# A change to a kernel

A Trainium2 kernel in raw Bass. Each change is traced through the code before it is run; then its result is given, and at the end why.

## The inputs

From the reference program:

~~~python
D_MODEL = 1024
BATCH = 1
SEQ = 512
DEPTH = 2
MEM_LEN = 256
EPS = 1e-6
SSM_HEADS = 16
SSM_HEAD_DIM = 64
D_SSM = SSM_HEADS * SSM_HEAD_DIM
SSM_GROUPS = 4
SSM_STATE = 128
SSM_CONV = 4
SSM_CHUNK = 128
CONV_CH = D_SSM + 2 * SSM_GROUPS * SSM_STATE
MLA_HEADS = 16
QK_NOPE = 64
QK_ROPE = 32
V_DIM = 64
Q_LORA = 384
KV_LORA = 256
D_ATTN = MLA_HEADS * V_DIM
ROPE_THETA = 10000.0
Q_BLOCK = 128
D_MIX = D_SSM + D_ATTN
_O1 = D_SSM
_O2 = _O1 + CONV_CH
_O3 = _O2 + SSM_HEADS
_O4 = _O3 + Q_LORA
_O5 = _O4 + KV_LORA
D_IN = _O5 + QK_ROPE
IN_SPLITS = (_O1, _O2, _O3, _O4, _O5)
MEM_HEADS = 4
MEM_HEAD_DIM = D_MODEL // MEM_HEADS
D_FF = 2816
FFN_CONV = 3
CTX_LEN = 256
GRID_W = 64
N_MIXERS = 3
HEAD_DIM = 64
N_HEADS = D_MODEL // HEAD_DIM
N_KV_HEADS = max(1, N_HEADS // 4)
NA_WIN_H = 8
NA_WIN_W = 16
NA_QCOLS = 16
NA_KCOLS = NA_QCOLS + NA_WIN_W
SWA_RADIUS = 128
D_FF_2 = ((8 * D_MODEL // 3 + 127) // 128) * 128
CONV_W = 3
RMS_EPS = 1e-6
NEG_INF = -1e30
def setup_inputs(seed=0):
    out = dict(first_inputs(seed))
    for name, value in second_inputs(seed + 1).items():
        if name != "x":
            out[name + "_2"] = value
    return out
def setup_inputs(seed=0):
    import zlib
    import numpy as np
    out = dict(_drawn_inputs(seed))
    spreads = {}
    factors = {'ssm_norm': 3.758,
     'q_norm': 4.401,
     'attn_out_norm': 3.351,
     'norm_mem_q': 8.0,
     'norm_mem_kv': 8.0,
     'norm_ffn': 3.464,
     'ffn_conv_b': 3.363,
     'g_attn_2': 8.0,
     'g_ffn_2': 6.501,
     'na_g_q_2': 8.0,
     'na_g_k_2': 8.0,
     'na_rpb_2': 6.698,
     'swa_g_q_2': 8.0,
     'swa_g_k_2': 8.0,
     'swa_sink_2': 8.0,
     'ffn_conv_b_2': 6.983}
    for name, (base, spread) in spreads.items():
        noise = np.random.default_rng([zlib.crc32(name.encode()), seed]).standard_normal(out[name].shape)
        drawn = base * np.exp(spread * noise) if base else spread * noise
        out[name] = jnp.asarray(drawn.astype(out[name].dtype))
    for name, factor in factors.items():
        out[name] = (out[name] * factor).astype(out[name].dtype)
    return out
~~~

## The kernel

This version passes the check below. Parts that the changes do not touch are left out, as marked.

~~~python
from contextlib import ExitStack
import numpy as np
import concourse.bass as bass
from concourse import mybir
F32 = mybir.dt.float32
F32R = mybir.dt.float32r
I32 = mybir.dt.int32
ALU = mybir.AluOpType
ACT = mybir.ActivationFunctionType
AX = mybir.AxisListType
P = 128
SEQ, CTX, DM = 512, 256, 1024
LAYERS = 2
KD = DM // P
QB = SEQ // P
EPS = 1e-6
SSM_HEADS, SSM_DIM, GROUPS, STATE = 16, 64, 4, 128
PER_GROUP = SSM_HEADS // GROUPS
XBC = (SSM_HEADS * SSM_DIM + 2 * GROUPS * STATE) // P
TAPS = 4
NOPE, ROPE, VD = 64, 32, 64
QL, KVL = 384 // P, 256 // P
MLA_HEADS, PAIRS = 16, 8
MEM = 256
MEM_HEADS = 4
FF = 2816 // P
FTAPS = 3
HEADS, HD, KV_HEADS = 16, 64, 4
KV_CHUNKS = KV_HEADS * HD // P
GRID_W, WIN_H, WIN_W = 64, 8, 16
NEG = -1e30
THETA = 10000.0
RING = 4
TILE = 1024
# ... lines 35 to 60 left out
class Linear:
    def __init__(self, key, tile0, split0, chunk0, n_m, n_k):
        self.tile0, self.split0, self.chunk0, self.n_m, self.n_k = tile0, split0, chunk0, n_m, abs(n_k)
        self.split = key[0] not in WHOLE
        self.per_m = -(-n_k // 8) if n_k else 1
        self.tiles = n_m * self.per_m if n_k >= 0 else 2 * self.n_k // 2
        self.done = tile0 + self.tiles
        self.pairs = n_k < 0
        self.bank = KV_CHUNKS if key == ("kc", 1) else 0
        self.used, self.used0 = ("tile_used", split0) if self.split else ("raw_used", tile0)
def place_linears():
    at, tile, split, chunk = {}, 0, 0, 0
    for key, n_m, n_k in linears():
# ... lines 74 to 80 left out
def columns():
    at, n = {}, 0
    def add(name, k):
        nonlocal n
        at[name] = n
# ... lines 86 to 88 left out
                        ("q_norm", QL), ("kv_norm", KVL), ("attn_norm", KD), ("mq_norm", KD), ("mkv_norm", KD),
                        ("ffn_norm", KD), ("fconv_w", FTAPS * 2 * FF), ("fconv_b", 2 * FF), ("dt_bias", 1),
                        ("a_log", 1), ("b_mod", 6 * KD), ("g_attn", KD), ("g_ffn", KD), ("gq", 1), ("gk", 1),
                        ("f2conv_w", FTAPS * 2 * FF), ("f2conv_b", 2 * FF)):
            add((name, l), k)
# ... lines 94 to 100 stand in the diff
FOLD_AT = SIN_AT + SEQ
SQUARE = 32
SELECT_AT = FOLD_AT + 2 * P - SQUARE
N_CONST = SELECT_AT + SSM_HEADS
MLA_SCALE = (NOPE + ROPE) ** -0.5
def build(nc, a_stream, a_x, a_mem, a_ctx, a_pos, a_cols, a_const, a_bias, a_mod, a_out):
    L, n_tiles = place_linears()
    COL, n_cols = columns()
    with ExitStack() as stack:
        place = {}
        def sb(name, shape, dt=F32):
            place[name] = nc.sbuf_base
            return stack.enter_context(nc.sbuf_tensor(name, shape, dt))
# ... lines 114 to 126 left out
        rstd = sb("rstd", [P, SEQ])
        lines = sb("lines", [P, 5, SEQ])
        rope_q, rope_kc, rope_ks, var, std = (lines[:, i, :] for i in range(5))
        quarters = sb("quarters", [P, 4, SEQ])
        prob, probT = quarters[:, 0:2, :], quarters[:, 2:4, :]
        ARENA = 23040
        arena = sb("arena", [P, ARENA])
        assert all(place[name] % LINE == 0 for name in ("ring", "x", "h", "ctx", "hc", "sq", "conv", "rstd", "lines", "quarters", "arena"))
        const = sb("const", [P, N_CONST])
        cols = sb("cols", [P, n_cols])
        mod = sb("mod", [P, LAYERS, 6 * KD, 2])
        gain = sb("gain", [P, LAYERS, 2, KD, 2])
        cond = sb("cond", [P, KD, 2])
        nmax = sb("nmax", [P, 4])
        psum_of = sb("psum_of", [P, 4])
        inv_of = sb("inv_of", [P, 4])
        top2 = sb("top2", [P, 2, 2])
        sum2 = sb("sum2", [P, 2, 2])
# ... lines 145 to 150 stand in the diff
        pair_of_ones = sb("pair_of_ones", [P, KD, 2])
        root_t = sb("root_t", [P, QB])
        var_t = sb("var_t", [P, QB])
        inv_t = sb("inv_t", [P, 2, QB])
        decay_a = sb("decay_a", [16, 1])
        nsink = sb("nsink", [P, HEADS])
# ... lines 157 to 159 left out
        conv_parts, const_parts = rounded("conv", [P, 4, SEQ]), rounded("const", [P, N_CONST])
        ps = stack.enter_context(nc.psum_tensor("ps", [P, 8, 512], F32))
        psf = ps[:, :, :].rearrange("p b n -> p (b n)")
        def cut(at, *shape, of=arena):
            n = int(np.prod(shape))
            assert at + n <= ARENA
            v = of[:, at:at + n]
            return v if len(shape) == 1 else v.rearrange(
                "p (" + " ".join("abc"[:len(shape)]) + ") -> p " + " ".join("abc"[:len(shape)]),
                **{k: s for k, s in zip("abc", shape)})
        def cut_parts(at, *shape):
            return cut(at, *shape, of=arena_parts)
        def K(name):
            return const[:, CONST_AT[name]:CONST_AT[name] + P]
        def col(key, i=0):
            return cols[:, bass.ds(COL[key] + i, 1)] if not isinstance(i, int) else cols[:, COL[key] + i:COL[key] + i + 1]
        ident, ones = K("ident"), K("ones")
        eye_r, anti_r = (const_parts[:, CONST_AT[name]:CONST_AT[name] + P] for name in ("eye", "anti"))
# ... lines 178 to 220 left out
        o_high, oc_high, z_high, z_rest = cut_parts(0, KD, SEQ), cut_parts(16384, KD, CTX), cut_parts(4096, KD, SEQ), cut_parts(8192, KD, SEQ)
# ... lines 222 to 227 left out
        q2 = cut(0, KD, SEQ)
        k2 = cut(4096, KD, SEQ + CTX)
        v2 = cut(10240, 6, DM)
        v2_swa = cut(7168, 6, KV_HEADS * HD)
        qc2 = cut(16384, KD, CTX)
        v2_shifted = nc.alloc_sbuf_tensor_at("v2_shifted", [P, 3, DM], F32, offset=place["rstd"])
# ... lines 234 to 239 stand in the diff
        for name in ("mem_in", "pos_in", "cols_in", "const_in", "tables_in", "ctx_in", "stored", "tile_used", "lin_free",
                     "sq_ready", "sq_added", "norm_mm", "mixed", "squared_gain", "final_done", "turned_sum", "spread", "var_ready", "std_ready", "newton", "rstd_ready", "normed", "modded",
                     "conv_base", "conv_tap", "xbc_ready", "silu_ready", "glu_ready",
                     "h_half", "h_ready", "raw_half", "raw_used", "tile_half", "half_ready", "rest_ready", "gh_ready", "g_ready", "ang", "trig", "rope_done", "kpe_mul", "kpe_ready", "q_proj", "q_evac", "k_evac", "v_evac", "o_evac",
                     "mla_inv", "mla_pn", "sc_done", "biased", "max_raw", "nm_ready", "p_done", "ri_ready", "pn_done", "pt_done",
                     "pt_ready", "pv_done", "dt_a", "dt_d", "tcol", "xs_t", "xd_evac", "xd2_ready", "b_t", "b_evac", "cb_done",
# ... lines 246 to 252 stand in the diff
        bias_in = [sem(f"bias_in{i}") for i in range(2)]
        mod_landed = [sem(f"mod_landed{i}") for i in range(MOD_TILES)]
        x_in = [sem(f"x_in{k}") for k in range(KD)]
        def wait(eng, name, value):
            if not isinstance(value, int) or value > 0:
                eng.wait_ge(S[name] if isinstance(name, str) else name, value)
# ... lines 259 to 269 left out
        class Norm:
            def __init__(self, n_chunks, width, features, exact=False, bank=4, pooled=False, tail=1, halves=True, turned=None, columns=1, slots=conv, late=False):
                self.i = len(norms)
                self.n, self.w, self.features, self.exact, self.bank = n_chunks, width, features, exact, bank
                self.columns, self.slots = columns, slots
                self.squares = 0 if not columns else n_chunks - 1 if pooled else n_chunks
                self.adds = n_chunks if pooled else max(0, n_chunks - tail - 1) if columns else 0
                self.tail = 0 if pooled else tail
                self.sums = 1 + self.tail if columns else 0
                self.halves = halves
                self.turned = turned
                self.turned0 = sum(m.turned is not None for m in norms)
                self.counted = columns < 2 and not late
                self.normed0 = sum(m.n * m.counted for m in norms)
                self.half0 = sum(m.n for m in norms if m.halves)
                self.sq0 = sum(m.squares for m in norms)
                self.add0 = sum(m.adds for m in norms)
                self.mm0 = sum(m.sums for m in norms)
                self.exact0 = sum(m.exact for m in norms)
                self.done = self.normed0 + n_chunks
                norms.append(self)
# ... lines 291 to 303 left out
        class Unscaled:
            def __init__(self, n, gain_of, high, rest):
                self.at, self.scaled, self.gain_of, self.high, self.rest = n * KD, n // 2 * 2, gain_of, high, rest
# ... lines 307 to 311 left out
        def pre_rest_dve(dve, pre, chunks):
            for k in chunks:
                dve.wait_ge(S["pre_high"], pre.at + k + 1)
                dve.scalar_tensor_tensor(out=pre.rest[k], in0=x[:, k, :], scalar=pre.gain_of(k), in1=pre.high[k].bitcast(F32),
                                         op0=ALU.mult, op1=ALU.subtract).then_inc(S["pre_rest"], 1)
# ... lines 317 to 375 left out
        def root_act(act, nm):
# ... lines 377 to 381 left out
            total, root, half_var, _ = nm.stats()
            act.activation(root, total, ACT.Sqrt, bias=col("eps"), scale=1.0 / nm.features).then_inc(S["std_ready"], 1)
# ... lines 384 to 390 left out
        def inverse_dve(dve, nm, spread=True, summed=False):
            total, t, half_var, r = nm.stats()
# ... lines 393 to 427 left out
        def split_dve(dve, nm, src, gain_of, high, rest, shift=None, moved=None, chunks=None, before=None, inverse=True, last=True):
# ... lines 429 to 435 left out
            def leave(k):
                dve.wait_ge(S["half_ready"], nm.half0 + k + 1)
                to, top = rest(k), high(k).bitcast(F32)
                if moved:
                    ins = dve.tensor_tensor(to, moved(k), top, ALU.subtract)
                elif shift:
                    ins = dve.scalar_tensor_tensor(out=to, in0=slot(nm, k), scalar=shift(k), in1=top, op0=ALU.add,
                                                   op1=ALU.subtract)
                else:
                    ins = dve.tensor_tensor(to, slot(nm, k), top, ALU.subtract)
# ... lines 446 to 687 left out
        def rows_pe(pe, lin, lhs, n_tok, width, ready=lambda k: (), hook={}, after=None, bank=0):
            per = TILE // width
            for t in range(lin.tiles):
# ... lines 691 to 695 left out
                for kk in range(per):
# ... lines 697 to 699 left out
                    part = slice(kk * width, (kk + 1) * width)
# ... lines 701 to 731 left out
            def __init__(self, n, u0, units):
                self.n, self.u0, self.units = n, u0, units
                self.scores, self.turned = (4 * 512, 5 * 512), (6 * 512, 7 * 512)
                self.prob, self.probT = prob, probT
# ... lines 736 to 743 left out
        def heads_of(a):
            return slice(a * HD, (a + 1) * HD)
        def att_pe(pe, A, p, half, par, first, last, fill={}):
            def scores(un, u0, n):
                wait(pe, "p_done", u0 + (n - 1))
                for name, value in un.get("ready", ()):
                    wait(pe, name, value)
                for (lo, hi) in un["keys"]:
                    for c, (q_op, k_op) in enumerate(un["qk"]):
                        mm = pe.matmul(psf[:, A.scores[n % 2] + lo:A.scores[n % 2] + hi], q_op, k_op(lo, hi),
                                       start=c == 0, stop=c == len(un["qk"]) - 1)
                mm.then_inc(S["sc_done"], 1)
# ... lines 756 to 805 left out
                    dve.tensor_tensor(part, part, add, ALU.add).then_inc(S["biased"], 1)
                if un["add"]:
                    dve.wait_ge(S["biased"], un["biased"])
                dve.tensor_reduce(nmax[:, c], sc, AX.X, ALU.max, negate=True).then_inc(S["nm_ready"], 1)
# ... lines 810 to 854 left out
        MLA_UNITS, MEM_UNITS, NA_UNITS, SWA_UNITS = 2 * QB, MEM_HEADS * QB, QB + CTX // P, QB
# ... lines 856 to 858 left out
        U_NA = LAYERS * per_layer
        U_SWA = U_NA + PAIRS * NA_UNITS
# ... lines 861 to 863 left out
        INV_NA = LAYERS * MEM_UNITS
        INV_SWA = INV_NA + PAIRS * NA_UNITS
        inv_wide = cut(22528, 2, P)
        class MlaUnit:
            def __init__(self, l, p, n):
                self.b, self.a, self.par = n // 2, n % 2, p % 2
                self.u = p * MLA_UNITS + n
                self.at = U_MLA[l] + self.u
                self.head = l * MLA_HEADS + 2 * p + self.a
                self.pair = l * PAIRS + p
                self.w = (self.b + 1) * P
                self.biased = B_MLA[l] + self.u + 1
                self.scores = ps[:, 3 + self.u % 3, 0:self.w]
                self.turned = ps[:, 6 + self.u % 2, 0:self.w]
                self.prob = conv[:, self.u % 4, 0:self.w]
                self.probT = quarters[:, self.u % 4, 0:self.w]
                self.c = slice(self.u % 4, self.u % 4 + 1)
# ... lines 881 to 971 left out
            def scores(un):
                wait(pe, "p_done", un.at - 2 if un.u >= 3 else first)
                if un.b == 0:
                    pe.wait_ge(S["q_evac"], un.head + 1)
                    pe.wait_ge(S["k_evac"], un.pair + 1)
                s = 2 * un.par + un.a
                pe.matmul(un.scores, qT[:, s, un.b * P:un.w], kT[:, s, 0:un.w], start=True, stop=True).then_inc(S["sc_done"], 1)
# ... lines 979 to 1053 left out
                dve.tensor_tensor(edge, edge, K("causal"), ALU.add).then_inc(S["biased"], 1)
                dve.wait_ge(S["biased"], un.biased)
                dve.tensor_reduce(nmax[:, un.c], un.scores, AX.X, ALU.max, negate=True).then_inc(S["nm_ready"], 1)
# ... lines 1057 to 1509 left out
        at = 0
# ... lines 1511 to 1515 left out
        for key in (("up2", 0), ("upc", 0), ("up2", 1)):
# ... lines 1517 to 1582 left out
        D_AT, at = {}, 0
        for key in (("down", 0), ("down", 1), ("down2", 0), ("downc", 0), ("down2", 1)):
# ... lines 1585 to 1587 left out
        def down_pe(pe, key, width, ready, hook={}, last_bank=()):
# ... lines 1589 to 1630 left out
        def down_act(act, key, pair0, width, then={}, inputs_first=False):
# ... lines 1632 to 1641 left out
        def down_dve(dve, key, to, width, gate=None, then={}, split=False, first={}):
            lin = L[key]
            def add(half):
                for m in range(4 * half, 4 * half + 4):
                    if gate is None:
                        ins = dve.tensor_tensor(to[:, m, :], to[:, m, :], ps[:, m, :width], ALU.add)
                    else:
                        ins = dve.scalar_tensor_tensor(out=to[:, m, :], in0=ps[:, m, :width], scalar=gate(m), in1=to[:, m, :],
# ... lines 1650 to 1666 left out
        def down_pool(pool, key, then={}, inputs=None):
# ... lines 1668 to 1677 left out
        def residual_dve(dve, lin, to, width, gate=None, then=None, half=None, banks=None):
            def op(i, j, m):
                of = ps[:, banks[m] if banks else j, :width]
                if gate is None:
                    ins = dve.tensor_tensor(to[:, m, :], to[:, m, :], of, ALU.add)
                else:
                    ins = dve.scalar_tensor_tensor(out=to[:, m, :], in0=of, scalar=gate(m), in1=to[:, m, :],
# ... lines 1685 to 1690 left out
        STEPS = 4 * MOD_TILES
# ... lines 1692 to 1698 left out
        def mod_tile_dve(dve, l, g, j):
            at = group_at(l, g)
            dve.wait_ge(mod_landed[j], at * 16 + 16)
            for kk in range(2):
                for v in range(2):
                    n, k = 4 * j + 2 * kk + v, 2 * j + kk
                    part, last = mod_tile[j][:, kk, :], n >= STEPS - 2
# ... lines 1706 to 1732 left out
        def mod_add_dve(dve, l):
            dve.wait_ge(S["mod_summed"], l + 1)
            bias = cols[:, COL["b_mod", l]:COL["b_mod", l] + 6 * KD].rearrange("p (g q) -> p g q", q=4)
# ... lines 1736 to 1773 left out
        def copy_act(act, lin, to, width, func=ACT.Copy, scale=1.0, then={}, skip=0):
# ... lines 1775 to 1789 left out
            dve.tensor_tensor(to, of_, top.bitcast(F32), ALU.subtract).then_inc(S["o_rest"], 1)
        def out_tile(n):
            return n // 8 * 4 + n % 4, n % 8 >= 4
        def out_pe(pe, l, hook={}):
# ... lines 1794 to 1808 left out
            for k in range(KD):
                pe.wait_ge(S["o_rest"], O_OUT[l] + k + 1)
# ... lines 1811 to 1825 left out
        def out_residual_dve(dve, l, to, tiles, then={}):
# ... lines 1827 to 1844 left out
        def z_split_dve(dve, l, *chunks):
            for k in chunks:
# ... lines 1847 to 1849 left out
                dve.scalar_tensor_tensor(out=z_rest[:, k, :], in0=z[:, k, :], scalar=col(("ssm_norm", l), k), in1=z_high[:, k, :].bitcast(F32),
                                         op0=ALU.mult, op1=ALU.subtract).then_inc(S["z_rest"], 1)
        def mem_pass(l):
            def units(p, half, par):
                out = []
                for hd in range(MEM_HEADS):
                    for b in range(QB):
                        qs = slice(b * P, (b + 1) * P)
# ... lines 1858 to 1866 left out
        def mem_dve(dve, l):
            def out(hd):
                at = 2 * (hd % 2)
                dve.wait_ge(S["mo_high"], l * MEM_HEADS + hd + 1)
                dve.tensor_tensor(h_parts[:, 2 * hd:2 * hd + 2, :], ps[:, at:at + 2, :], o_high[:, 2 * hd:2 * hd + 2, :].bitcast(F32),
                                  ALU.subtract).then_inc(S["mo_evac"], 1)
            att_dve(dve, mem_pass(l), 0, 0, 0, True, True, {QB * hd + 7: lambda hd=hd: out(hd) for hd in range(MEM_HEADS - 1)})
            out(MEM_HEADS - 1)
        def mem_act(act, l):
            def out(hd):
                act.wait_ge(S["pv_done"], U_MEM[l] + (hd + 1) * QB)
                at = 2 * (hd % 2)
                act.activation(o_high[:, 2 * hd:2 * hd + 2, :], ps[:, at:at + 2, :], ACT.Copy).then_inc(S["mo_high"], 1)
            att_act(act, mem_pass(l), 0, 0, 0, True, True, {QB * hd + 6: lambda hd=hd: out(hd) for hd in range(MEM_HEADS - 1)})
            out(MEM_HEADS - 1)
        N = []
        for l in range(LAYERS):
            N.append(dict(mix=Norm(KD, SEQ, DM, True, bank=5, tail=4 if l else 0, turned=4), q=Norm(QL, SEQ, QL * P, True, halves=False),
                          kv=Norm(KVL, SEQ, KVL * P, True, bank=5, halves=False),
# ... lines 1886 to 1891 left out
        N2.append(dict(a=Norm(KD, SEQ, DM, bank=6, turned=4, slots=sq), ac=Norm(KD, CTX, DM, bank=6, tail=4), f=Norm(KD, SEQ, DM, turned=4)))
# ... lines 1893 to 1902 left out
        QK_AT, at = {}, 0
        for key in (("qc", 0), ("kc", 0), ("q", 0), ("k", 0), ("q", 1), ("k", 1), ("kc", 1)):
# ... lines 1905 to 1908 left out
        def head_squares(eng, key, width, i, j):
            to, m = sq_parts[:, j, :width], i * 4 + j
            eng.wait_ge(S["qsq_ready"], QK_AT[key] + m + 1)
            eng.tensor_tensor(to, sq[:, j, :width], conv_parts[:, j, :width].bitcast(F32), ALU.subtract).then_inc(S["qsq_split"], 1)
        def qk_pe(pe, key, rhs, width, ready=lambda k: (), also=None, after=None, midway=None, finish=True):
# ... lines 1914 to 1929 left out
        def qk_act(act, key, width, scaled, behind_first=None):
            q0 = QK_AT[key]
            scale, bias = (1.0, "hd_eps") if scaled else (1.0 / HD, "eps")
            def op(i, j, m):
                if not (isinstance(i, int) and i == 0):
                    act.wait_ge(S["qsq_mm"], q0 + i * 4 + (j - 3))
                ins = act.activation(sq[:, j, :width], ps[:, L[key].bank + j, :width], ACT.Square)
                if key[1] == 0:
                    ins = act.activation(conv_parts[:, j, :width], ps[:, L[key].bank + j, :width], ACT.Square)
                ins.then_inc(S["qsq_ready"], 1)
# ... lines 1940 to 1942 left out
                act.activation(root_of[j % 2][:, :width], ps[:, 4 + j % 2, :width], ACT.Sqrt, bias=col(bias), scale=scale).then_inc(S["qstd_ready"], 1)
# ... lines 1944 to 1946 left out
        def qk_dve(dve, key, width, dst, gain_of, then=None, squares=False):
# ... lines 1948 to 1966 left out
        class Duo:
            def __init__(self, u0, inv0, blocks, prob, probT, evac, ready, turn_ready, value_ready={}, last_probT=None):
                self.u0, self.inv0, self.blocks, self.evac = u0, inv0, blocks, evac
                self.last_probT = last_probT
                self.prob, self.probT, self.ready, self.turn_ready, self.value_ready = prob, probT, ready, turn_ready, value_ready
                self.units = []
                for n, block in enumerate(blocks):
                    for heads in [(0, 1)] if block.w <= 512 else [(0,), (1,)]:
                        self.units.append(Unit(n, block, heads, len(self.units)))
            def block_done(self, n):
# ... lines 1977 to 1983 stand in the diff
                return psf[:, TURNED:TURNED + un.step * len(un.heads)].rearrange("p (a k) -> p a k", a=len(un.heads))[:, :, 0:un.w]
            def turned_to(self, n):
                return self.cut(self.last_probT if self.last_probT and n >= len(self.units) - LAST_UNITS else self.probT, n)
            def cut(self, tiles, n):
# ... lines 1988 to 1995 stand in the diff
                self.step = 512 if len(heads) == 2 else 640
                self.c = slice(heads[0], heads[-1] + 1)
        LAST_UNITS = 6
        def early_output(pe, lin, rhs, ready):
            def products(m, *chunks):
                t = lin.tile0 + m
                for k in chunks:
# ... lines 2003 to 2006 left out
                    pe.wait_ge(S["o_rest"], ready(k))
# ... lines 2008 to 2015 left out
                products(0, KD - 1)
                products(1, KD - 1)
            return [lambda: products(0, 0, 1, 2), lambda: products(0, 3, 4, 5, 6), behind]
        def duo_pe(pe, D, fill):
# ... lines 2020 to 2029 stand in the diff
                pe.wait_ge(S["p_done"], D.u0 + n + 1)
                wait(pe, "pt_ready", D.u0 + n)
                un = D.units[n]
                for i in range(len(un.heads)):
                    for b in range(un.w // P):
                        mm = pe.transpose(D.turned(n)[:, i, b * P:(b + 1) * P], D.cut(D.prob, n)[:, i, b * P:(b + 1) * P], ident)
                mm.then_inc(S["pt_done"], 1)
            def spread(n):
                v = D.block_done(n)
                if v is None:
                    return
                pe.wait_ge(S["inv_wide"], D.inv0 - INV_NA + v + 1)
                wait(pe, "inv_row", D.inv0 - INV_NA + v)
                pe.transpose(psf[:, INVERSE:INVERSE + P], inv_wide[:, v % 2, :], ident).then_inc(S["inv_spread"], 1)
            def values(n):
                v = D.block_done(n)
                if v is None:
# ... lines 2047 to 2058 left out
            N = len(D.units)
# ... lines 2060 to 2080 left out
        def duo_exps_act(act, D, n):
            un = D.units[n]
            act.wait_ge(S["nm_ready"], D.u0 + n + 1)
            wait(act, "pt_done", D.u0 + n - 1)
            wait(act, "ri_ready", D.inv0 + un.block - 1)
            for i, a in enumerate(un.heads):
                ins = act.activation(D.cut(D.prob, n)[:, i, :], D.scores(n)[:, i, :], ACT.Exp, bias=top2[:, un.block % 2, a:a + 1],
                                     accum_out=sum2[:, un.block % 2, a:a + 1])
            ins.then_inc(S["p_done"], 1)
# ... lines 2090 to 2094 left out
        def duo_inverse_dve(dve, D, v):
            wait(dve, "inv_wide", D.inv0 - INV_NA + v - 1)
            dve.reciprocal(inv2[:, v % 2, :], sum2[:, v % 2, :]).then_inc(S["ri_ready"], 1)
        def duo_wide_pool(pool, D, v):
            pool.wait_ge(S["ri_ready"], D.inv0 + v + 1)
            wait(pool, "inv_spread", D.inv0 - INV_NA + v - 1)
            pool.tensor_copy(inv_wide[:, v % 2, :].rearrange("p (a d) -> p a d", a=2),
                             inv2[:, v % 2, :].unsqueeze(2).to_broadcast([P, 2, HD])).then_inc(S["inv_wide"], 1)
        def early_rest_pool(pool, lin, step):
            if step == 0:
                rest_first(pool, lin, 0, 0)
            elif step == 1:
                rest_second(pool, lin, 0, 0)
            elif step == 2:
                rest_first(pool, lin, 0, 1)
            elif step == 3:
                rest_second(pool, lin, 0, 1)
        def duo_out_dve(dve, D, v):
            block, at = D.blocks[v], D.inv0 - INV_NA + v + 1
            dve.wait_ge(S["inv_spread"], at)
            wait(dve, D.evac, v)
            dve.tensor_copy(inv_row[:, :], psf[:, INVERSE:INVERSE + P]).then_inc(S["inv_row"], 1)
            dve.wait_ge(S["inv_row"], at)
            dve.wait_ge(S["pv_done"], D.v0 + v + 1)
            dve.tensor_tensor(block.to, block.view(psf[:, VALUES:VALUES + P]), block.view(inv_row[:, :]), ALU.mult).then_inc(S[D.evac], 1)
        def na_blocks():
            out = []
            for p in range(PAIRS):
                cols_of = lambda a, p=p: slice(p * P + a * HD, p * P + (a + 1) * HD)
                def values(b, cols_of=cols_of):
# ... lines 2125 to 2144 left out
        NA = Duo(U_NA, INV_NA, na_blocks(), na_prob, na_probT, "na_evac", [("lin_free", L["v", 0].chunk0 + 1)],
# ... lines 2146 to 2151 left out
        def na_pool(pool):
            pool.wait_ge(S["tile_used"], L["v", 0].split0 + L["v", 0].tiles)
            def shift(half, lower):
                cs = slice(half * 512, half * 512 + 512)
                if lower:
                    pool.tensor_copy(v2_shifted[64:P, :, cs], v2[0:64, 1:4, cs]).then_inc(S["shifted"], 1)
                else:
                    pool.tensor_copy(v2_shifted[0:64, :, cs], v2[64:P, 0:3, cs]).then_inc(S["shifted"], 1)
# ... lines 2160 to 2164 left out
            blocks = len(NA.blocks)
            for v in range(blocks):
                if v <= 2:
                    pool.wait_ge(S["shifted"], 2 + v)
                duo_wide_pool(pool, NA, v)
                if v <= 1:
                    pool.wait_ge(S["inv_wide"], v + 1)
                    shift(1, v == 1)
                p, at = divmod(v, NA_UNITS)
                if at == NA_UNITS - 1 and p + 2 < PAIRS:
                    pool.wait_ge(S["biased"], B_NA + (p + 1) * QB)
                    na_bias(pool, p + 2)
                if v == blocks - LAST_UNITS:
                    pool.wait_ge(S["pv_done"], U_NA + blocks - LAST_UNITS)
# ... lines 2179 to 2181 left out
        def na_dve(dve):
            added = [0]
            def top(n):
                un = NA.units[n]
                dve.wait_ge(S["sc_done"], U_NA + n + 1)
                for lo, hi, bias in un.of.add:
                    dve.wait_ge(bias_in[un.of.p % 2], 32 * (un.of.p // 2 + 1))
                    part = NA.scores(n)[:, :, lo:hi]
                    dve.tensor_tensor(part, part, bias, ALU.add).then_inc(S["biased"], 1)
                    added[0] += 1
                    dve.wait_ge(S["biased"], B_NA + added[0])
                dve.tensor_reduce(top2[:, un.block % 2, un.c], NA.scores(n), AX.X, ALU.max, negate=True).then_inc(S["nm_ready"], 1)
            def inverse(v):
                dve.wait_ge(S["p_done"], U_NA + v + 1)
                duo_inverse_dve(dve, NA, v)
# ... lines 2197 to 2199 left out
            N = len(NA.units)
# ... lines 2201 to 2212 left out
        def na_act(act):
# ... lines 2214 to 2217 left out
            N = len(NA.units)
# ... lines 2219 to 2233 left out
        def rope2_pe(pe, m):
            pe.wait_ge(S["lin_free"], L["q", 1].chunk0 + m + 1 if m < KD else L["k", 1].chunk0 + m - KD + 1)
            wait(pe, "rot_sin", m - 1)
            pe.matmul(ps[:, 6 + m % 2, :], K("rot"), rope2_chunk(m), start=True, stop=True).then_inc(S["rot_mm"], 1)
        def rope2_dve(dve, m):
            dve.wait_ge(S["rot_mm"], m + 1)
            wait(dve, "roped", m - 3)
            dve.tensor_tensor(conv[:, m % 4, :], ps[:, 6 + m % 2, :], const[:, SIN_AT:SIN_AT + SEQ], ALU.mult).then_inc(S["rot_sin"], 1)
            dve.wait_ge(S["rot_sin"], m + 1)
            dve.wait_ge(S["rot_cos"], m + 1)
            dve.tensor_tensor(rope2_chunk(m), rope2_chunk(m), conv[:, m % 4, :], ALU.add).then_inc(S["roped"], 1)
        def rope2_pool(pool, m):
            pool.wait_ge(S["rot_mm"], m + 1)
            pool.tensor_tensor(rope2_chunk(m), rope2_chunk(m), const[:, COS_AT:COS_AT + SEQ], ALU.mult).then_inc(S["rot_cos"], 1)
        def key_slots(kv):
            own, turned = kv // 2, KV_CHUNKS + kv // 2
            return (own, turned) if kv % 2 == 0 else (turned, own)
        def turn_keys_pool(pool):
            pool.wait_ge(S["raw_used"], L["v", 1].done)
            for c in range(KV_CHUNKS):
                pool.wait_ge(S["roped"], KD + c + 1)
                pool.wait_ge(S["lin_free"], L["kc", 1].chunk0 + c + 1)
                wait(pool, "k_turned", 2 * c)
                pool.tensor_copy(k2[0:HD, KV_CHUNKS + c, :], k2[HD:P, c, :]).then_inc(S["k_turned"], 1)
                pool.wait_ge(S["k_turned"], 2 * c + 1)
                pool.tensor_copy(k2[HD:P, KV_CHUNKS + c, :], k2[0:HD, c, :]).then_inc(S["k_turned"], 1)
        def swa_blocks():
            out = []
            for p in range(PAIRS):
                kv = p // 2
# ... lines 2264 to 2287 stand in the diff
        def swa_dve(dve):
            added = [0]
            def top(n):
# ... lines 2291 to 2311 stand in the diff
                v = SWA.block_done(n)
                if v is not None:
                    duo_out_dve(dve, SWA, v)
            def rest_of_pair(p):
                o_rest_dve(dve, O_SWA + p, o_high[:, p, :], h_parts[:, p, :], h[:, p, :])
            N, per = len(SWA.units), len(SWA.units) // PAIRS
# ... lines 2318 to 2327 stand in the diff
        def swa_act(act):
            def high_of_pair(p):
                o_high_act(act, O_SWA + p, "swa_evac", (p + 1) * SWA_UNITS, o_high[:, p, :], h[:, p, :])
# ... lines 2331 to 2344 stand in the diff
                    first_high(act, L["o", 1])
            high_of_pair(PAIRS - 1)
        def of(t, w=None):
            return (lambda k: t[:, k, :]) if w is None else (lambda k: t[:, k, 0:w])
        def pair_of(high_of, rest_of):
# ... lines 2350 to 2355 left out
        X, H, HC, CX, MH = of(x), of(h), of(hc), of(ctx), of(m_h)
        HP, HCP = of(h_parts), of(hc_parts)
        moved = lambda k: sq[:, k % 4, :]
        rest_of = lambda parts: (lambda k: parts[k])
        MR = of(m_rest)
# ... lines 2361 to 2401 left out
        block = stack.enter_context(nc.Block())
# ... lines 2403 to 2418 left out
        def _(pe):
# ... lines 2420 to 2461 left out
            for l in range(LAYERS):
# ... lines 2463 to 2489 left out
                else:
# ... lines 2491 to 2502 left out
                    pe.wait_ge(S["rot_sin"], ROT0)
# ... lines 2504 to 2511 left out
        def _(dve):
            for l in range(LAYERS):
# ... lines 2514 to 2524 left out
                    dve.tensor_copy(blocks_r, K("blocks")).then_inc(S["blocks_ready"], 1)
                    dve.tensor_copy(selectors, const[:, SELECT_AT:SELECT_AT + SSM_HEADS]).then_inc(S["blocks_ready"], 1)
                    dve.tensor_copy(eye_r, K("eye")).then_inc(S["blocks_ready"], 1)
                    dve.tensor_copy(anti_r, K("anti")).then_inc(S["blocks_ready"], 1)
# ... lines 2529 to 2561 left out
                def late(j):
# ... lines 2563 to 2582 left out
            dve.tensor_scalar(nsink[:, :], cols[:, COL["sink"]:COL["sink"] + HEADS], -1.0, None, ALU.mult).then_inc(S["nsink_ready"], 1)
            for l in range(LAYERS):
                n = N2[l]
                if l == 0:
                    def end(k):
# ... lines 2588 to 2781 left out
        def _(pool):
# ... lines 2783 to 2790 left out
            for l in range(LAYERS):
                n = N[l]
                if l == 0:
                    first_rest(pool, L["small", l])
                    pool.dma_start(const[:, 2 * P:], a_const[:, 2 * P:]).then_inc(S["tables_in"], 16)
# ... lines 2796 to 2839 left out
def tiles_of(w):
    k, m = w.shape
    nk, nm = k // P, m // P
    per = -(-nk // 8)
# ... lines 2844 to 2846 left out
def row_tiles_of(w):
    k, m = w.shape
    width = min(512, m)
    per = TILE // width
# ... lines 2851 to 2854 left out
def pack_stream(a):
    plan, n_tiles = place_linears()
    out = np.zeros((n_tiles, P, TILE), np.float32)
    def put(key, tiles):
        assert len(tiles) == plan[key].tiles, key
        out[plan[key].tile0:plan[key].done] = tiles
    half, rot = ROPE // 2, np.r_[ROPE // 2:ROPE, 0:ROPE // 2]
# ... lines 2862 to 2889 left out
    for l in range(LAYERS):
        w = (a["na_w_qkv_2"] if l == 0 else a["swa_w_qkv_2"])[0]
        kv = HEADS * HD if l == 0 else KV_HEADS * HD
# ... lines 2893 to 2896 left out
        for key in ("k", "kc"):
            put((key, l), tiles_of(k))
        for key in ("v", "vc"):
# ... lines 2900 to 2911 left out
def pack_columns(a):
    at, n = columns()
    out = np.zeros((P, n), np.float32)
    def put(key, v):
        v = np.asarray(v, np.float32).reshape(-1, P).T
        out[:, at[key]:at[key] + v.shape[1]] = v
    rows = np.arange(P)
    for l in range(LAYERS):
        for key, name in (("norm_mix", "norm_mix"), ("conv_w", "ssm_conv_w"), ("conv_b", "ssm_conv_b"), ("ssm_norm", "ssm_norm"),
                          ("q_norm", "q_norm"), ("kv_norm", "kv_norm"), ("attn_norm", "attn_out_norm"), ("mq_norm", "norm_mem_q"),
                          ("mkv_norm", "norm_mem_kv"), ("ffn_norm", "norm_ffn"), ("b_mod", "b_mod_2"), ("g_attn", "g_attn_2"),
                          ("g_ffn", "g_ffn_2")):
# ... lines 2924 to 2933 left out
        put(("gq", l), np.tile((a["na_g_q_2"] if l == 0 else a["swa_g_q_2"])[0], 2))
        put(("gk", l), np.tile((a["na_g_k_2"] if l == 0 else a["swa_g_k_2"])[0], 2))
    put("final_norm", a["final_norm"])
    out[:, at["eps"]], out[:, at["half_eps"]], out[:, at["hd_eps"]] = EPS, -0.5 * EPS, HD * EPS
    out[:, at["sink"]:at["sink"] + HEADS] = a["swa_sink_2"][0][None, :]
# ... lines 2939 to 2941 left out
    sign = np.where(rows % ROPE < ROPE // 2, -1.0, 1.0)
# ... lines 2943 to 2946 left out
def pack_constants():
    out = np.zeros((P, N_CONST), np.float32)
    i, j = np.arange(P)[:, None], np.arange(P)[None, :]
    def put(name, v):
        out[:, CONST_AT[name]:CONST_AT[name] + P] = v
    put("ident", i == j)
    put("ones", 1.0)
    put("blocks", i // HD == j // HD)
    put("causal", np.where(j <= i, 0.0, NEG))
    put("anti", np.where(j >= i, 0.0, NEG))
    put("eye", i == j)
    half = HD // 2
    put("rot", np.where((i // HD == j // HD) & (j % HD < half) & (i % HD == j % HD + half), -1.0, 0.0)
        + np.where((i // HD == j // HD) & (j % HD >= half) & (i % HD == j % HD - half), 1.0, 0.0))
    t = np.arange(SEQ)
    n_axis = HD // 4
    inv = (np.float32(THETA) ** (-np.arange(n_axis, dtype=np.float32) / np.float32(n_axis))).astype(np.float32)
# ... lines 2964 to 3009 left out
~~~

## The check

Each version is built for the chip and then run in the instruction-level simulator with its race detector on. The run must end, and the outputs must be finite and agree with the reference within bounds. A version can fail by a data race, a semaphore race, a deadlock, NaN or inf, wrong values, a read of memory that it has not written, or a refusal by the build. The simulator fills memory that was never written with NaN and refuses most reads of bytes that still belong to an earlier tile.

## Change 1, to the kernel above

~~~diff
--- before.py
+++ after.py
@@ -94,7 +94,7 @@
     for name, k in (("final_norm", KD), ("sink", HEADS), ("cond", 2 * KD), ("eps", 1), ("half_eps", 1), ("hd_eps", 1), ("inv_freq", 1), ("q_sin", 1), ("k_sin", 1)):
         add(name, k)
     return at, n
-CONST_NAMES = ["ident", "ones", "blocks", "causal", "anti", "eye", "rot"]
+CONST_NAMES = ["ident", "ones", "blocks", "anti", "causal", "eye", "rot"]
 CONST_AT = {k: i * P for i, k in enumerate(CONST_NAMES)}
 COS_AT = len(CONST_NAMES) * P
 SIN_AT = COS_AT + SEQ
@@ -145,6 +145,7 @@
         inv2 = sb("inv2", [P, 2, 2])
         raw2 = sb("raw2", [P, 2, 2])
         esink = sb("esink", [P, 2, 2])
+        sink_in = sb("sink_in", [P, 2, 2])
         inv_row = sb("inv_row", [P, P])
         sum_t = sb("sum_t", [P, 2 * QB])
         mixed_t = sb("mixed_t", [P, QB])
@@ -234,6 +235,7 @@
         na_prob = [quarters[:, 2 * s:2 * s + 2, :].rearrange("p a b -> p (a b)") for s in range(2)]
         na_probT = [cut(20480 + 1024 * s, 1024) for s in range(2)]
         swa_prob = [cut(8704 + 1024 * s, 1024) for s in range(2)]
+        crossed = [cut(10752 + 2 * P * s, 2 * P) for s in range(2)]
         swa_probT = [cut(11264 + 1024 * s, 1024) for s in range(3)]
         bias_of = [t[:, :, :].rearrange("p a b -> p (a b)").rearrange("p (a b k) -> p a b k", a=2, b=QB) for t in (sq, conv)]
         S = {}
@@ -246,7 +248,7 @@
                      "cb_evac", "csb_done", "rows_split", "out_rows", "out_scaled", "part_out", "z_high", "z_rest", "ecs_ready", "anti_added", "e_ready", "prev_first", "m_ready", "st_done", "prev_step",
                      "cs_ready", "y_done", "y_evac", "yz_ready", "cond_ready", "mod_step", "mod_turned", "mod_folded", "mod_summed",
                      "mod_ready", "gain_ready", "qsq_ready", "qsq_split", "qsq_mm", "blocks_ready", "qstd_ready", "qrstd_ready", "rot_mm",
-                     "rot_cos", "rot_sin", "roped", "shifted", "inv_wide", "inv_spread", "inv_row", "sink_exp", "sum_ready", "mo_evac", "na_evac", "swa_evac", "o_high", "o_rest", "mo_high",
+                     "rot_cos", "rot_sin", "roped", "shifted", "inv_wide", "inv_spread", "inv_row", "sink_in", "sink_exp", "sum_ready", "crossed", "mo_evac", "na_evac", "swa_evac", "o_high", "o_rest", "mo_high",
                      "k_proj", "lat_high", "lat_rest", "mw_high", "mw_rest", "k_turned", "pre_high", "pre_rest", "pre_rows", "pre_scaled", "nsink_ready"):
             S[name] = sem(name)
         landed = [sem(f"landed{i}") for i in range(RING)]
@@ -1977,7 +1979,8 @@
                 un = self.units[n]
                 return un.block if un.heads[-1] == 1 else None
             def scores(self, n):
-                un, at = self.units[n], n % 2 * 1024
+                un = self.units[n]
+                at = n % 2 * 1024 + (0 if len(un.heads) == 2 else 512 - (un.w - CTX))
                 return psf[:, at:at + un.step * len(un.heads)].rearrange("p (a k) -> p a k", a=len(un.heads))[:, :, 0:un.w]
             def turned(self, n):
                 un = self.units[n]
@@ -1988,8 +1991,9 @@
                 un = self.units[n]
                 return tiles[n % len(tiles)][:, 0:un.step * len(un.heads)].rearrange("p (a k) -> p a k", a=len(un.heads))[:, :, 0:un.w]
         class Block:
-            def __init__(self, p, kv, w, q, k, v, to, view=lambda t: t, add=()):
+            def __init__(self, p, kv, w, q, k, v, to, view=lambda t: t, add=(), crossed=None):
                 self.p, self.kv, self.w, self.q, self.k, self.v, self.to, self.view, self.add = p, kv, w, q, k, v, to, view, add
+                self.crossed = crossed
         class Unit:
             def __init__(self, block, of_, heads, n):
                 self.block, self.of, self.heads, self.n, self.w = block, of_, heads, n, of_.w
@@ -2020,10 +2024,16 @@
             def scores(n):
                 un = D.units[n]
                 wait(pe, "p_done", D.u0 + n - 1)
-                for lo, hi, key in un.of.k:
-                    for i, a in enumerate(un.heads):
-                        for at, end in ((lo, hi),) if hi <= 512 or lo >= 512 else ((lo, 512), (512, hi)):
-                            mm = pe.matmul(D.scores(n)[:, i, at:end], un.of.q(heads_of(a)), k2[heads_of(a), un.of.kv[a], key + at - lo:key + end - lo],
+                if un.of.crossed:
+                    a, win, key = un.heads[0], un.w - CTX, un.of.k[0][2]
+                    own, other = heads_of(a), heads_of(1 - a)
+                    pe.wait_ge(S["crossed"], 2 * un.of.p + 2)
+                    pe.matmul(D.scores(n)[:, 0, win:], un.of.crossed(other), k2[other, un.of.kv[1 - a], SEQ:SEQ + CTX], start=True, stop=True)
+                    mm = pe.matmul(D.scores(n)[:, 0, 0:win], un.of.q(own), k2[own, un.of.kv[a], key:key + win], start=True, stop=True)
+                else:
+                    for lo, hi, key in un.of.k:
+                        for i, a in enumerate(un.heads):
+                            mm = pe.matmul(D.scores(n)[:, i, lo:hi], un.of.q(heads_of(a)), k2[heads_of(a), un.of.kv[a], key:key + hi - lo],
                                            start=True, stop=True)
                 mm.then_inc(S["sc_done"], 1)
             def turn(n):
@@ -2264,24 +2274,48 @@
                 for b in range(QB):
                     lo_b, hi_b = max(b - 1, 0), min(b + 2, QB)
                     win = (hi_b - lo_b) * P
-                    add = []
-                    if b > 0:
-                        add.append((0, P, anti_r.bitcast(F32)))
-                    if b < QB - 1:
-                        add.append(((b + 1 - lo_b) * P, (b + 2 - lo_b) * P, K("causal")))
+                    add = [(0, K("anti")) if b == QB - 1 else (P, K("causal"))]
+                    if 0 < b < QB - 1:
+                        add = [(None, const[:, CONST_AT["anti"]:CONST_AT["anti"] + 2 * P])]
                     k = [(0, win + CTX, lo_b * P)] if hi_b == QB else [(0, win, lo_b * P), (win, win + CTX, SEQ)]
                     def values(kb, a, kv=kv, lo_b=lo_b, win=win):
                         return v2_swa[:, lo_b + kb if kb * P < win else QB + kb - win // P, kv * HD:(kv + 1) * HD]
                     qs = slice(b * P, (b + 1) * P)
-                    out.append(Block(p, key_slots(kv), win + CTX, lambda hs, p=p, qs=qs: q2[hs, p, qs], k, values, h[:, p, qs], add=add))
+                    out.append(Block(p, key_slots(kv), win + CTX, lambda hs, p=p, qs=qs: q2[hs, p, qs], k, values, h[:, p, qs], add=add,
+                                     crossed=(lambda hs, p=p, b=b: crossed[p % 2][hs, (b - 1) * P:b * P]) if win + CTX > 512 else None))
             return out
         SWA = Duo(U_SWA, INV_SWA, swa_blocks(), swa_prob, swa_probT, "swa_evac",
                   [("lin_free", L["vc", 1].freed), ("roped", ROT0), ("k_turned", 2 * KV_CHUNKS)], [("lin_free", L["v", 1].freed)])
         SWA.v0 = U_SWA
         def swa_pool(pool):
-            blocks = len(SWA.blocks)
-            for v in range(blocks):
+            blocks, per = len(SWA.blocks), len(SWA.units) // PAIRS
+            def cross(p):
+                pool.wait_ge(S["roped"], p + 1)
+                wait(pool, "sc_done", U_SWA + (p - 2) * per + per - 1 if p >= 2 else 0)
+                wait(pool, "inv_wide", INV_SWA - INV_NA + (p - 2) * QB + QB if p >= 2 else 0)
+                pool.tensor_copy(crossed[p % 2][HD:P, :], q2[0:HD, p, P:3 * P]).then_inc(S["crossed"], 1)
+                pool.wait_ge(S["crossed"], 2 * p + 1)
+                pool.tensor_copy(crossed[p % 2][0:HD, :], q2[HD:P, p, P:3 * P]).then_inc(S["crossed"], 1)
+                pool.wait_ge(S["crossed"], 2 * p + 2)
+            def sink_of(v, n, p):
+                pool.wait_ge(S["nm_ready"], U_SWA + n + 1)
+                pool.tensor_tensor(sink_in[:, v % 2, :], top2[:, v % 2, :], nsink[:, 2 * p:2 * p + 2], ALU.subtract).then_inc(S["sink_in"], 1)
+            def total(v, n):
+                pool.wait_ge(S["p_done"], U_SWA + n + 1)
+                pool.wait_ge(S["sink_exp"], v + 1)
+                pool.tensor_tensor(sum2[:, v % 2, :], sum2[:, v % 2, :], esink[:, v % 2, :], ALU.add).then_inc(S["sum_ready"], 1)
+            cross(0)
+            cross(1)
+            for n, un in enumerate(SWA.units):
+                if SWA.block_done(n) is None:
+                    continue
+                v, p = un.block, un.of.p
+                sink_of(v, n, p)
+                total(v, n)
                 duo_wide_pool(pool, SWA, v)
+                early_rest_pool(pool, L["o", 1], v - (blocks - SWA_UNITS))
+                if v % QB == QB - 1 and p + 2 < PAIRS:
+                    cross(p + 2)
                 early_rest_pool(pool, L["o", 1], v - (blocks - SWA_UNITS))
         def swa_pe(pe):
             duo_pe(pe, SWA, early_output(pe, L["o", 1], pair_of(of(o_high), HP), lambda k: O_SWA + k + 1))
@@ -2291,21 +2325,24 @@
                 un, c = SWA.units[n], SWA.units[n].c
                 at, v = 2 * un.of.p, un.block % 2
                 dve.wait_ge(S["sc_done"], U_SWA + n + 1)
-                for lo, hi, mask in un.of.add:
-                    part = SWA.scores(n)[:, :, lo:hi]
-                    dve.tensor_tensor(part, part, mask.unsqueeze(1).to_broadcast([P, len(un.heads), P]), ALU.add).then_inc(S["biased"], 1)
+                for lo, mask in un.of.add:
+                    if lo is None:
+                        part = SWA.scores(n)[:, 0, 0:4 * P].rearrange("p (c k) -> p c k", c=2)[:, :, 0:P]
+                        mask = mask.rearrange("p (c k) -> p c k", c=2)
+                    else:
+                        part = SWA.scores(n)[:, :, lo:lo + P]
+                        mask = mask.unsqueeze(1).to_broadcast([P, 2, P])
+                    dve.tensor_tensor(part, part, mask, ALU.add).then_inc(S["biased"], 1)
                     added[0] += 1
                 dve.wait_ge(S["biased"], B_SWA + added[0])
                 dve.tensor_reduce(raw2[:, v, c], SWA.scores(n), AX.X, ALU.max, negate=True).then_inc(S["max_raw"], 1)
                 dve.wait_ge(S["max_raw"], n + 1)
+                wait(dve, "sink_in", un.block - 1)
                 dve.tensor_tensor(top2[:, v, c], raw2[:, v, c], nsink[:, at + c.start:at + c.stop], ALU.min).then_inc(S["nm_ready"], 1)
             def inverse(n):
                 v = SWA.block_done(n)
                 if v is None:
                     return
-                dve.wait_ge(S["p_done"], U_SWA + n + 1)
-                dve.wait_ge(S["sink_exp"], n + 1)
-                dve.tensor_tensor(sum2[:, v % 2, :], sum2[:, v % 2, :], esink[:, v % 2, :], ALU.add).then_inc(S["sum_ready"], 1)
                 dve.wait_ge(S["sum_ready"], v + 1)
                 duo_inverse_dve(dve, SWA, v)
             def out(n):
@@ -2318,10 +2355,10 @@
             for n in range(N + 3):
                 if n < N:
                     top(n)
+                if 2 <= n <= N + 1:
+                    inverse(n - 2)
                 if n >= 3:
                     out(n - 3)
-                if 1 <= n <= N:
-                    inverse(n - 1)
                 if n % per == 4 and n > per:
                     rest_of_pair(n // per - 1)
             rest_of_pair(PAIRS - 1)
@@ -2331,14 +2368,13 @@
             N, per = len(SWA.units), len(SWA.units) // PAIRS
             for n in range(N + 1):
                 if n < N:
-                    un = SWA.units[n]
                     duo_exps_act(act, SWA, n)
-                    for a in un.heads:
-                        ins = act.activation(esink[:, un.block % 2, a:a + 1], cols[:, COL["sink"] + 2 * un.of.p + a:COL["sink"] + 2 * un.of.p + a + 1],
-                                             ACT.Exp, bias=top2[:, un.block % 2, a:a + 1])
-                    ins.then_inc(S["sink_exp"], 1)
                 if n > 0:
                     duo_copy_act(act, SWA, n - 1)
+                if n < N and SWA.block_done(n) is not None:
+                    v = SWA.units[n].block
+                    act.wait_ge(S["sink_in"], v + 1)
+                    act.activation(esink[:, v % 2, :], sink_in[:, v % 2, :], ACT.Exp).then_inc(S["sink_exp"], 1)
                 if n % per == 3 and n > per:
                     high_of_pair(n // per - 1)
                 if n == N - LAST_UNITS:
~~~

### Trace

1. The hunks, in order.
- CONST_NAMES: "anti" moves to slot 3 (384) and "causal" to slot 4 (512).
- New SBUF `sink_in`, 16 bytes per partition.
- New `crossed`, two arena cuts of 256 at 10752 and 11008.
- New semaphores sink_in and crossed.
- `Duo.scores`: single-head units get a column offset.
- `Block` gains `crossed`.
- `duo_pe.scores`: a crossed branch is added and the split at 512 removed.
- `swa_blocks`: new mask tuples and a crossed lambda.
- `swa_pool`: `cross`, `sink_of`, `total`, and `early_rest_pool` lines.
- `swa_dve`: masks, a sink_in wait, the sum moved out, inverse at n-2.
- `swa_act`: one sink exp per block.

2. Constants. `put` and `K` both index through CONST_AT, so the swap is consistent. Anti at 384 and causal at 512 are adjacent, so `CONST_AT["anti"]` to +256 holds anti then causal. Both lie in `const[:, 2 * P:]`, loaded by the Pool DMA. The swap is harmless.

3. Arena. v2_swa is 7168..8704, swa_prob 8704..10752, crossed 10752..11264, and swa_probT starts at 11264. The four k2 chunks used here end at 7168. There is no overlap within the phase. Earlier phases used these bytes (NA's v2 at 10240). `cross(0)` waits on `roped` >= 1, which follows chunk 0 of layer 1's q projection. The order of the Pool block is left out, so what ran before is not fully printed.

4. Score placement. b=0 and b=3 have w=512 and two heads with step 512. b=1 and b=2 have w=640 and single heads. That gives six units per pair: 0; 1,2; 3,4; 5. For w=640 the offset is 512-(640-256)=128. The window takes 128..512 (bank 0) and the context takes 512..768 (bank 1), or banks 2 and 3 for odd n. Does either matmul cross a bank? No: 384 and 256 columns each stay inside one. Row tiles 0-63 and 64-127 write different banks, so the Trainium skill's rule about row tiles in one bank is respected. The increment sits on the last matmul, and the Trainium skill (TensorE) says matmuls complete in program order.

5. Do the crossed operands hold the right head? For a=0, `other` is partitions 64..127. `cross` copies q2[0:HD, p, P:3P] there, which is head 0's queries. `key_slots` for even kv gives (own, turned), so kv[1] at 64..127 is the turned copy of the same kv head. b=1 reads columns 0..128 and b=2 reads 128..256, matching q2 columns P..3P. k[0][2] is lo_b*P in both cases. For w=512 blocks, ranges are (0,256),(256,512) or (0,512), so dropping the split is safe there. NA counts one unit per block, which means w at most 512. The values match.

6. Reuse of crossed. `cross(p+2)` waits on sc_done U_SWA+p*6+5, the count after unit 4 of pair p, its last crossed unit. For cross(2) that is U_SWA+5. PE waits on crossed 2p+2. q2 chunk p is later overwritten by `o_high[:, p, :]`, but only after swa_evac (p+1)*4, which follows the scores and so the copies. This is ordered.

7. Masks. Middle block: score columns 0..512 viewed as two runs of 256, the first 128 of each, give 0..128 and 256..384. Causal belongs at (b+1-lo_b)*P = 256 for b=1 and b=2, and anti at 0. b=0 uses causal at 128; b=3 uses anti at 0, broadcast over two heads. DVE takes one PSUM input and one SBUF input. Each unit has one add, and `added` counts it.

8. Sink. top2 = min(-max, -sink), and sink_in = top2 - nsink = top2 + sink, so the exp is the same quantity as before. `top` for block v waits on sink_in v-1, so Pool has read the slot of block v-2. esink[v%2] is rewritten after sink_in v+1; Pool has by then passed total(v-2) and the ri_ready it feeds. sink_in's own slot is protected because `total` waits on sink_exp v+1. No stale access is visible.

9. Could the new chain deadlock? At DVE iteration n, inverse(n-2) needs sum_ready, hence p_done of n-2 and an ACT exp placed after copy(n-3). ACT exps(n) needs the inverse of block v-2, whose last unit is at most n-2; DVE reaches it after top(n), which needs scores and sink_in v-1. PE's loop around `spread` is left out, so its position relative to the new lag cannot be checked. Nothing printed closes a cycle.

10. The Pool loop's tail. After `duo_wide_pool(pool, SWA, v)` the diff adds `early_rest_pool(pool, L["o", 1], v - (blocks - SWA_UNITS))`, then the `if` with `cross(p + 2)`, and then the old line `early_rest_pool(pool, L["o", 1], v - (blocks - SWA_UNITS))` remains as context. Is it really called twice? Both are at loop-body indentation, neither is removed, and no condition separates them. With blocks=32 and SWA_UNITS=4, v=28 gives step 0: rest_first(0,0) twice. v=29 gives rest_second(0,0) twice, v=30 rest_first(0,1) twice, v=31 rest_second(0,1) twice. Before the change each ran once.

11. What does a second run do? The bodies of rest_first and rest_second are left out, but they are the Pool steps that make the low part of a split weight tile for the output projection, on the semaphores raw_half and raw_used, which count cumulatively. `early_output` on PE consumes tiles 0 and 1 of this linear. If the steps increment, the four duplicates leave raw_half and raw_used two ahead each. PE's threshold for a tile is then met before its last Pool write, and later tiles of the same linear are released before Pool has written them. Even a step whose value is idempotent rewrites bytes that PE has already been told are ready, with no wait by Pool on PE's read between the two calls. An in-place subtraction would also give wrong values, but the unordered access comes first.

12. Does any guard make the second call a no-op? `early_rest_pool` chooses purely by `step`, with no memory of earlier calls. Nothing printed stops it.

13. The rest of the diff. `wait(dve, "inv_wide", v-1)` and the ri_ready thresholds still match one inverse per block. Pool touches only SBUF. The removed DVE waits on p_done and sink_exp are re-created in `total`.

14. Weighing. The crossed scores, masks and sink chain hold as printed. The duplicated `early_rest_pool` is met in the last pair on every schedule, and over-counts and rewrites the rest tiles that PE reads. The forecast is a failure, first as an unordered access to weight parts between Pool and PE; wrong values or a hang are lesser possibilities, since the helper bodies are hidden.

Verdict before the run: it fails with a data race (chance of passing: 10 in 100).

### Result

The version read memory that it had not written, or went out of bounds.

~~~text
RuntimeError: Attempt to read data for sbuf tensor const (id: 18) accessed memory that's potentially conflicting with
  - const_parts_58 (line 115, 
~~~

## Trying a fix

The message, cut after `line 115, `, says that a read through `const` met bytes held by the overlapping tensor `const_parts_58`. `dve.tensor_copy(anti_r, K("anti"))` writes the anti columns (384 to 511 since change 1) through `const_parts`, so the old SWA mask read them as `anti_r.bitcast(F32)`. Change 1 reads them through `const`, in `K("anti")` for the last block and in the 256-column slice for the middle blocks. That slice also spans columns 512 to 639, causal, which only `const` has written, so a new view alone cannot serve. A repair has to give both masks one owner. Copying causal through `const_parts` beside `nsink`, after the printed MLA use, keeps the merged add and leaves `K("causal")` valid there. The second `early_rest_pool` call, found in step 10, goes too.

~~~diff
--- before.py
+++ after.py
@@ -2275,7 +2275,8 @@
                     lo_b, hi_b = max(b - 1, 0), min(b + 2, QB)
                     win = (hi_b - lo_b) * P
-                    add = [(0, K("anti")) if b == QB - 1 else (P, K("causal"))]
+                    masks = const_parts[:, CONST_AT["anti"]:CONST_AT["anti"] + 2 * P].bitcast(F32)
+                    add = [(0, anti_r.bitcast(F32)) if b == QB - 1 else (P, masks[:, P:2 * P])]
                     if 0 < b < QB - 1:
-                        add = [(None, const[:, CONST_AT["anti"]:CONST_AT["anti"] + 2 * P])]
+                        add = [(None, masks)]
                     k = [(0, win + CTX, lo_b * P)] if hi_b == QB else [(0, win, lo_b * P), (win, win + CTX, SEQ)]
                     def values(kb, a, kv=kv, lo_b=lo_b, win=win):
@@ -2314,5 +2315,4 @@
                 total(v, n)
                 duo_wide_pool(pool, SWA, v)
-                early_rest_pool(pool, L["o", 1], v - (blocks - SWA_UNITS))
                 if v % QB == QB - 1 and p + 2 < PAIRS:
                     cross(p + 2)
@@ -2617,4 +2617,5 @@
             mixed_dve(dve, N2[0]["a"], final)
             inverse_dve(dve, N2[0]["a"], False)
+            dve.tensor_copy(const_parts[:, CONST_AT["causal"]:CONST_AT["causal"] + P], K("causal"))
             dve.tensor_scalar(nsink[:, :], cols[:, COL["sink"]:COL["sink"] + HEADS], -1.0, None, ALU.mult).then_inc(S["nsink_ready"], 1)
             for l in range(LAYERS):
~~~

Every SWA mask read now goes through `const_parts`, which has written both masks. The new copy precedes `nsink` on the same engine, so the counted DVE work before the SWA scores covers it, and no count changes. Rounding -1e30 leaves the mask effective. The rest steps run once again. The risks are a left-out later read of `K("causal")`, and a deadlock in the hidden PE loop from the inverse moved one unit later. Chance of passing: 75 in 100.

The patched version passed the check.

The run confirms that reading both SWA masks through `const_parts`, after causal is copied there, removes the refusal; it was not run on a chip. The patch meets the ownership rule and keeps the merged add, at the price of one more DVE copy. For this fault it only quiets the check: the masks that are added are in effect the same, read under another name. The sentence that a repair has to give both masks one owner holds only for the merged add; two adds, each reading its mask under the name that wrote it, as before the change, would also meet the rule, but that form was not run with this change. That no later reader of `K("causal")` exists, and that the copy follows the MLA use, rested on left-out lines. Removing the duplicate call was never run alone.

## Why change 1 failed

The rule comes from the stated check and the message: bytes that two names share count as belonging to the name through which they were last written, and most reads under the other name are refused, even when the values are the same. Before the change each mask was read under the name that had written it, anti by the bitcast and causal by `K("causal")`.

On a chip the two names are likely the same bytes, and the copy stands in the first layer loop of the DVE block, ahead of the loop that follows `nsink`. This read would therefore likely be harmless, and only the checker objects (not run on a chip).

The trace in hindsight. The miss began at step 2. It checked that `put` and `K` share `CONST_AT` and that the two masks are adjacent and loaded, but it stopped at the DMA and did not look for a later writer. Its conclusion about the swap of slots stands, since the patched version keeps the swap and passed. Step 7 then checked the mask columns, the operand spaces and the count of adds, but not the name under which each mask is read. The diff shows `anti_r.bitcast(F32)` being replaced by `K("anti")`, and the kernel prints both the slice `anti_r` and the copy that writes it.

Steps 10 and 12 rightly found `early_rest_pool` called twice for v = 28 to 31. The patched version removes one call. The effect of the duplicate was never run alone, so step 11's choice of an unordered access was not established. Step 14 forecast that access as the first failure, though the duplicate cannot occur before v = 28, while the anti mask is already read for block 1. Its statement that the masks "hold as printed" is false under this check.

To carry over. When a change alters the name through which shared bytes are read, or widens a slice over bytes that another name may have written, find the last write to every part of those bytes and the name it used, even if the values are identical.
